# A change to a kernel

A Trainium2 kernel in raw Bass. Each change is traced through the code before it is run; then its result is given, and at the end why.

## The inputs

From the reference program:

~~~python
D_MODEL = 2048
BATCH = 1
SEQ = 256
DEPTH = 2
CHUNK = 64
N_LEFT_CHUNKS = 8
BAND = (N_LEFT_CHUNKS + 1) * CHUNK
A_HEADS = 16
A_HEAD_DIM = 64
A_WIDTH = A_HEADS * A_HEAD_DIM
MAX_REL = 128
N_REL = 2 * MAX_REL + 1
S5_WIDTH = D_MODEL // 2
S5_GROUP = 16
S5_GROUPS = S5_WIDTH // S5_GROUP
S5_STATE = 64
DT_MIN = 0.001
DT_MAX = 0.1
C_HEADS = 16
C_HEAD_DIM = 128
C_WIDTH = C_HEADS * C_HEAD_DIM
Q_BLOCK = 128
EVEN_MIX = A_WIDTH + S5_WIDTH
W_IN_EVEN = 3 * A_WIDTH + S5_WIDTH + A_WIDTH + S5_WIDTH
W_IN_ODD = 3 * C_WIDTH + C_WIDTH + C_HEADS
N_EVEN = (DEPTH + 1) // 2
N_ODD = DEPTH // 2
EPS = 1e-6
N_EVEN_2 = (DEPTH + 1) // 2
N_ODD_2 = DEPTH // 2
NORM_EPS = 1e-6
NEG_INF = -1e30
FORCE_SCORE = 1e30
TINY = 1e-30
D_A = D_MODEL
A_DK = 128
A_HEADS_2 = D_A // 128
A_DV = D_A // A_HEADS_2
A_QK = A_HEADS_2 * A_DK
A_CHUNK = 64
D_B = D_MODEL
B_HEADS = 16
B_DH = D_B // B_HEADS
B_KV = 4
B_HPG = B_HEADS // B_KV
B_KVW = B_KV * B_DH
CMP_LEN = 32
CMP_STRIDE = 16
SEL_LEN = 64
def setup_inputs(seed=0):
    out = dict(first_inputs(seed))
    for name, value in second_inputs(seed + 1).items():
        if name != "x":
            out[name + "_2"] = value
    return out
def setup_inputs(seed=0):
    import zlib
    import numpy as np
    out = dict(_drawn_inputs(seed))
    spreads = {}
    factors = {'norm_even_g': 3.808,
     's5_lambda_re': 64.0,
     's5_lambda_im': 33.88,
     's5_log_dt': 34.128,
     's5_b_re': 47.48,
     's5_b_im': 48.336,
     's5_c_re': 47.368,
     's5_c_im': 48.808,
     'w_glu': 3.265,
     'b_glu': 33.26,
     'norm_odd_g': 8.0}
    for name, (base, spread) in spreads.items():
        noise = np.random.default_rng([zlib.crc32(name.encode()), seed]).standard_normal(out[name].shape)
        drawn = base * np.exp(spread * noise) if base else spread * noise
        out[name] = __import__('jax').numpy.asarray(drawn.astype(out[name].dtype))
    for name, factor in factors.items():
        out[name] = (out[name] * factor).astype(out[name].dtype)
    return out
~~~

## The kernel

This version passes the check below. Parts that the changes do not touch are left out, as marked.

~~~python
from contextlib import ExitStack
import math
import numpy as np
import concourse.bass as bass
from concourse import mybir
F32 = mybir.dt.float32
U32 = mybir.dt.uint32
ALU = mybir.AluOpType
ACT = mybir.ActivationFunctionType
AX_X = mybir.AxisListType.X
P = 128
T = 256
D = 2048
KT = D // P
# ... lines 15 to 22 left out
HEADS = 16
# ... lines 24 to 52 left out
def columns(spec):
    out, at = {}, 0
    for name, width in spec:
        out[name] = (at, width)
        at += width
    return out, at
PARAMS, N_PARAMS = columns([
    ("g_even", KT), ("g_odd", KT), ("g_final", KT), ("g_even2", KT), ("g_odd2", KT), ("g_final2", KT),
    ("lam_re", 32), ("lam_im", 32), ("log_dt", 32), ("d_skip", PAIRS), ("b_glu", PAIRS),
    ("b_forget", 1), ("lb", HEADS), ("gain", HEADS), ("pe_k", CMP_LEN), ("pe_v", CMP_LEN),
    ("rg", RGB * 16)])
RG_COLS = dict(w=0, b=4, ba=5, bi=6, lam=7)
# ... lines 65 to 71 stand in the diff
        self.base, self.n, self.i, self.per = 0, 0, 0, 0
    def mark(self, instruction):
        instruction.then_inc(self.sem, 1)
        self.n += 1
        return instruction
    def settle(self):
        self.eng.wait_ge(self.sem, self.base + self.i * self.per + self.n)
# ... lines 79 to 83 left out
class Load:
    def __init__(self, slot, src, width, freed, others=0):
        self.slot, self.src, self.width, self.freed, self.others = slot, src, width, freed, others
class Phase:
    def __init__(self, turns, units, loads, scratch=()):
        self.turns, self.units, self.loads, self.scratch = turns, units, loads, scratch
class Fast:
    def __init__(self, ph, pairs, kh, first, one_set=False):
        self.ph, self.pairs, self.kh, self.first, self.one_set = ph, pairs, kh, first, one_set
# ... lines 93 to 96 left out
def plan(phases):
    units = 0
# ... lines 99 to 124 left out
def program(nc, a, out):
    with ExitStack() as ctx:
        def sb(name, shape, dt=F32):
            return ctx.enter_context(nc.sbuf_tensor(name, shape, dt))
        def signal(name):
            s = ctx.enter_context(nc.semaphore(name))
            signals.append(s)
            return s
        signals = []
        psum = ctx.enter_context(nc.psum_tensor("psum", [P, 8, 512], F32))
        bank = [psum[:, n, :] for n in range(8)]
# ... lines 136 to 141 left out
        def pcol(name, a0=0, width=None):
            c, w = PARAMS[name]
            return par[:, c + a0:c + a0 + (w - a0 if width is None else width)]
        def ccol(name, a0=0, width=None):
            c, w = CONSTS[name]
            return con[:, c + a0:c + a0 + (w - a0 if width is None else width)]
        ident, ones = ccol("ident"), ccol("ones")
        ssq = sb("ssq", [P, T])
        rstd = sb("rstd", [P, T])
# ... lines 151 to 167 left out
        wide_a = sb("wide_a", [P, 8, T])
# ... lines 169 to 183 left out
        def tiles(name, n):
            return lambda i: a[name][ds(i, 1), n].rearrange("a p n -> (a p) n")
        even1 = Phase(PAIRS, 6, [Load(n, tiles("w_even1", n), SLOT, n + 1) for n in range(4)] +
                      [Load(6, None, 0, 6, 2)] +
                      [Load(n, tiles("w_even1", n), SLOT, n + 1) for n in range(4, 6)])
        glu = Phase(1, 8, [Load(n, tiles("w_glu", n), SLOT, 2 * n + 2) for n in range(4)])
        def four(name, slots):
# ... lines 191 to 197 stand in the diff
        hgrn = Phase(HEADS, 14, [Load((0, 1, 2, 4)[n], tiles("w_hgrn", n), SLOT, (6, 7, 13, 14)[n]) for n in range(4)],
                     (3,))
        gates = Phase(1, 1, [Load(3, tiles("w_gates", 0), KT * 3 * HEADS + P - 3 * HEADS, 1)])
        cmp_in = Phase(GROUPS, 2, [Load((5, 6)[n], tiles("w_cmp_in", n), SLOT, n + 1) for n in range(2)])
        cmp_w1 = Phase(1, 4, [Load((4, 2, 3, 6)[n], tiles("w_cmp1", n), SLOT, n + 1) for n in range(4)] +
                       [Load(9, tiles("w_cmp2", 0), 2 * P, 4)])
        nsa = Phase(GROUPS, 42, [Load(n % 4, tiles("w_nsa", n), SLOT, 7 * (n // 2) + 6 + n % 2) for n in range(12)],
                    (5, 6))
        out3 = Phase(8, 14, four("w_out3", (0, 1, 2, 3)), (5, 6, 8, 9))
        rg = Phase(RGB, 14, [Load(n, tiles("w_rg", n), SLOT, (6, 7, 13, 14)[n]) for n in range(4)] +
                   [Load(7, tiles("w_rgg", 0), 8 * P, 11)])
        first, rest = four("w_out4", (0, 1, 2, 3)), [Load(8 + n, tiles("w_out4b", n), 8 * P, 7 * n + 7)
                                                     for n in range(2)]
        out4 = Phase(4, 14, [first[0], first[1], rest[0], first[2], first[3], rest[1]])
        phases = plan([even1, glu, out1, forget, odd1, out2, hgrn, cmp_in, gates, cmp_w1, nsa, out3,
# ... lines 213 to 216 left out
        fast_odd = Fast(odd1, tuple((2 * n, 2 * n + 1, None) for n in range(4)), 8, 8, True)
# ... lines 218 to 223 left out
        def at(slot, c0, c1):
            if slot < RING:
                return ring[:, slot, c0:c1]
            if slot == 7:
                return ring[:, 6, HALF_SLOT + c0:HALF_SLOT + c1]
            return mix_flat[:, (20, 24)[slot - 8] * T + c0:(20, 24)[slot - 8] * T + c1]
# ... lines 230 to 265 left out
        sums_odd = [sums_in(mix_flat[:, 0:4 * 8 * P], 8)[:, f] for f in range(4)]
# ... lines 267 to 276 left out
        q_two, k_two, v_two, z_two, gate_two = w2, w5, w8, w6[:, 0, :, :], w6[:, 1, :, :]
# ... lines 278 to 283 left out
        raw, raw_last = mix[:, 16:32, :], mix[:, 0:16, :]
# ... lines 285 to 287 left out
        used = ctx.enter_context(nc.semaphore("used"))
# ... lines 289 to 293 left out
        def done(ph, i, unit):
            return ph.base + i * ph.units + unit
        def wait_load(pe, ph, i, n):
            ld = ph.loads[n]
            pe.wait_ge(landed[ld.slot], ld.land0 + i * ld.land_per)
        def tile(ph, n, t):
            return at(ph.loads[n].slot, t * P, (t + 1) * P)
        squares = signal("squares")
        ssq_ready = signal("ssq_ready")
        sum_ready = signal("sum_ready")
        rms_guess = signal("rms_guess")
# ... lines 305 to 310 stand in the diff
        sq_ready = signal("sq_ready")
        x_final = signal("x_final")
        sums_made, forms_made = signal("sums_made"), signal("forms_made")
        first_read, later_read = signal("first_read"), signal("later_read")
        q_ready, k_ready, v_ready = signal("q_ready"), signal("k_ready"), signal("v_ready")
        s_ready = signal("s_ready")
# ... lines 317 to 334 left out
        f_in, f_ln, f_cum, ck_ready = (signal(n) for n in ("f_in", "f_ln", "f_cum", "ck_ready"))
        cum_made = signal("cum_made")
# ... lines 337 to 366 left out
        nc_ = sb("neg_cum", [16, T])
        fl = wide_a[0:16, 0:4, :]
# ... lines 369 to 386 left out
        def after(n):
            return n + CREDIT
# ... lines 389 to 396 left out
        def _(sp):
            def fill(ph, ld, i, first):
# ... lines 399 to 412 left out
                else:
                    back, unit = ld.free_later
                    sp.wait_ge(used, ph.base + (i + back) * ph.units + unit)
                sp.dma_start(at(ld.slot, 0, ld.width), ld.src(i)).then_inc(landed[ld.slot], 16)
# ... lines 417 to 440 left out
        def _(pe):
# ... lines 442 to 450 left out
            def values(ph, i, n, dst, units=1):
# ... lines 452 to 456 left out
                mm.then_inc(used, units)
            def norm(out_n):
                pe.wait_ge(ssq_ready, after(out_n + 1))
                pe.matmul(bank[7][:, 0:T], ones, ssq[:, :], start=True, stop=False)
                pe.wait_ge(tail_squared, after(2 * out_n + 2))
                pe.matmul(bank[7][:, 0:T], ones, sq[:, 1, :], start=False, stop=True).then_inc(sum_ready, 1)
            def norm_pair(out_n):
                pe.wait_ge(ssq_ready, after(out_n + 1))
# ... lines 465 to 477 stand in the diff
                        pe.wait_ge(squares, after(k // 4 + 1))
                    mm = pe.matmul(bank[7][:, 0:T], ones, mix[:, k, :], start=k == 0, stop=k == KT - 1)
                mm.then_inc(sum_ready, 1)
            def block_products(f, i, q, act, sums, sums_needed, late=None, banks_free=(), hooks=(), begun=0,
                               tokens_out=False, last_form=None):
# ... lines 483 to 486 left out
                def run(unit, dst, weight, tokens, new, k0=0, k1=kh):
                    for j in range(k0, k1):
                        stationary, moving = (tokens(j), weight(j)) if tokens_out else (weight(j), tokens(j))
                        mm = pe.matmul(dst, stationary, moving, start=new and j == 0,
# ... lines 491 to 504 left out
                pe.wait_ge(first_read, after(2 * g))
# ... lines 506 to 511 left out
                pe.wait_ge(later_read, after(5 * g - 1))
                run(2, second, form(0), lambda j: sums[1][:, j], True, 0, upto)
                pe.wait_ge(later_read, after(5 * g))
# ... lines 515 to 530 left out
                pe.wait_ge(later_read, after(5 * g + 1))
                run(4, second, block(2), lambda j: sums[2][:, j], False)
                pe.wait_ge(first_read, after(2 * g + 1))
# ... lines 534 to 537 left out
                pe.wait_ge(later_read, after(5 * g + 2))
                run(6, second, form(2), lambda j: act(1, j, later), False)
                pe.wait_ge(sums_made, after(sums_needed))
                pe.wait_ge(later_read, after(5 * g + 3))
# ... lines 542 to 643 left out
            unscaled(lambda k: tile(even1, 0, k), bank[0][:, 0:T], raw, 0)
# ... lines 645 to 649 left out
                if b > 3:
                    pe.wait_ge(glu_t, after(b - 3))
                if b % 2 == 0:
                    wait_load(pe, glu, 0, b // 2)
                glu_block(b, 7 if b < 3 else 0, 8)
            pe.wait_ge(o_used, after(PAIRS))
# ... lines 656 to 663 stand in the diff
                s_base = 2 * PAIRS
                def scores():
                    k_pair = fast_odd.number(i, 1)
                    pe.wait_ge(first_read, after(2 * k_pair + 2))
                    pe.wait_ge(later_read, after(5 * k_pair + 5))
                    for e in range(2):
                        causal_scores(bank[3 + e], k_two[:, e, :], q_two[:, e, :]).then_inc(s_ready, 1)
# ... lines 671 to 673 left out
                def mix_values():
                    v_pair = fast_odd.number(i, 2)
                    pe.wait_ge(o_used, after(PAIRS + i))
                    pe.wait_ge(first_read, after(2 * v_pair + 2))
                    pe.wait_ge(later_read, after(5 * v_pair + 5))
                    for e in range(2):
                        pe.wait_ge(pt_used, after(s_base + 2 * i + e + 1))
                        o = bank[7][:, e * T:(e + 1) * T]
                        pe.matmul(o, v_two[:, e, 0:P], probT[:, e, 0:T], start=True, stop=False)
# ... lines 683 to 694 stand in the diff
                block_products(fast_odd, i, 1, of_h, sums_odd, 12)
                block_products(fast_odd, i, 2, of_h, sums_odd, 12, None, (), ((3, scores),), 0, True)
                block_products(fast_odd, i, 3, of_h, sums_odd, 12, None, (),
                               ((3, lambda: turn(0)), (4, lambda: turn(1)), (6, mix_values)))
            two_heads(0, True)
            with pe.Fori(1, TWO_HEADS) as i:
# ... lines 701 to 732 left out
            def attend(j):
                v_pair = fast_h.number(j, 1)
                pe.wait_ge(att_ready, after(j + 1))
                pe.wait_ge(first_read, after(2 * v_pair + 2))
                pe.wait_ge(later_read, after(5 * v_pair + 5))
# ... lines 738 to 755 left out
            def head(i, first, second=False):
                f_pair = fast_h.number(i, 0)
                if first:
# ... lines 759 to 766 left out
                    pe.wait_ge(first_read, after(2 * f_pair + 2))
                    values(hgrn, 0, 2, bank[0])
                    pe.wait_ge(later_read, after(5 * f_pair + 5))
# ... lines 770 to 785 left out
            pe.wait_ge(first_read, after(2 * last_pair + 2))
# ... lines 787 to 789 left out
            pe.wait_ge(later_read, after(5 * last_pair + 5))
# ... lines 791 to 833 left out
            def all_read(i, q):
                g = fast_nsa.number(i, q)
                pe.wait_ge(first_read, after(2 * g + 2))
                pe.wait_ge(later_read, after(5 * g + 5))
# ... lines 838 to 885 left out
            def rg_block(i, first):
# ... lines 887 to 897 left out
                def plain(n, dst, units):
# ... lines 899 to 901 left out
                    mm.then_inc(used, units)
# ... lines 903 to 920 left out
        def _(s):
            st = Steps(s, step_sem["act"])
            def norm(n, loaded=True):
                if not loaded:
                    st.mark(s.activation(unused[:, :], ccol("ones", 0, 1), ACT.Abs_reciprocal_sqrt))
                st.settle()
                s.wait_ge(sum_ready, after(n + 1))
                s.activation(rstd[:, :], bank[7][:, 0:T], ACT.Abs_reciprocal_sqrt, bias=ccol("eps"), scale=1.0 / D)\
                    .then_inc(rms_guess, 1)
            def norm_pair():
# ... lines 931 to 933 left out
                s.activation(rstd[:, :], nv, ACT.Abs_reciprocal_sqrt).then_inc(rms_guess, 1)
                s.wait_ge(final_mean, after(1))
                s.activation(sq[:, 0, :], ssq[:, :], ACT.Abs_reciprocal_sqrt).then_inc(final_guess, 1)
            def keep_raw(block, g, dst):
                s.activation(dst, block, ACT.Copy, scale=g).then_inc(raw_ready, 1)
            def first_reads(f, i, q, dst, added=None, between=None):
                n_pair = f.number(i, q)
                s.wait_ge(used, done(f.ph, i, 7 * q + 1))
                s.wait_ge(later_read, after(5 * n_pair - 1))
                s.activation(kept, bank[f.bank(q)][:, 0:P], ACT.Copy).then_inc(first_read, 1)
                if between is not None:
                    between()
                s.wait_ge(used, done(f.ph, i, 7 * q + 5))
                if added is not None:
                    s.wait_ge(x_added, after(added))
                s.activation(dst[:, 0, 0:P], bank[f.bank(q)][:, 0:P], ACT.Copy).then_inc(first_read, 1)
            def block_reads(f, turns, first, x_before, tail=None, g=None, x_raw=None, scaled=None,
                            between=None):
# ... lines 952 to 960 left out
                def turn(n, final, between=None):
                    i = first + n
                    for q in range(2):
# ... lines 964 to 967 left out
                        if final and q:
                            for c in range(2):
# ... lines 970 to 978 left out
                                if scaled is not None:
                                    square = s.activation(sq_scaled[:, c, :], one(x, k), ACT.Square,
                                                          scale=scaled[:, k])
# ... lines 982 to 1003 left out
            s.activation(s5t[:, 0, :], pcol("log_dt"), ACT.Exp).then_inc(s5_act, 1)
            s.wait_ge(sp_in, after(1))
            st.mark(s.activation(rgt[:, 1, :], rgt[:, 0, :], ACT.Exp, scale=-1.0))
            s.activation(lbt[:, 1, :], lbt[:, 0, :], ACT.Exp).then_inc(sp_exp, 1)
            s.wait_ge(s5_mid, after(1))
            s.activation(s5[:, 0, 0:32], s5t[:, 1, :], ACT.Exp).then_inc(s5_act, 1)
# ... lines 1010 to 1019 left out
            with s.Fori(0, PAIRS) as i:
                s.wait_ge(used, done(even1, i, 1))
                s.wait_ge(first_scaled, after(1))
                s.wait_ge(y_used, after(i))
                s.activation(uT[:, :], bank[0][:, 0:T], ACT.Copy).then_inc(u_ready, 1)
                s.wait_ge(used, done(even1, i, 2))
                s.activation(qT[:, :], bank[1][:, 0:T], ACT.Copy, scale=64 ** -0.5).then_inc(q_ready, 1)
# ... lines 1027 to 1033 left out
                s.wait_ge(used, done(even1, i, 3))
                s.activation(kT[:, :], bank[0][:, 0:T], ACT.Copy).then_inc(k_ready, 1)
                s.wait_ge(used, done(even1, i, 4))
                s.activation(vN[:, :], bank[1][:, 0:T], ACT.Copy).then_inc(v_ready, 1)
# ... lines 1038 to 1041 left out
                s.wait_ge(used, done(even1, i, 5))
                s.activation(gate[:, :], bank[0][:, 0:T], ACT.Tanh, scale=0.5).then_inc(za_tanh, 1)
                for e in range(2):
                    s.wait_ge(pt_ready, after(2 * i + e + 1))
                    s.activation(probT[:, e, :], bank[HEAD_BANKS[e]][:, 0:384], ACT.Copy).then_inc(pt_used, 1)
                s.wait_ge(used, done(even1, i, 6))
                s.activation(sq[:, 0, :], bank[1][:, 0:T], ACT.Tanh, scale=0.5).then_inc(zb_tanh, 1)
                s.wait_ge(gelu_in, after(i + 1))
                s.activation(sq[:, 1, :], w4[:, 1, :], ACT.Tanh, scale=GELU_S).then_inc(gelu_t, 1)
            for b in range(8):
                s.wait_ge(used, done(glu, 0, b + 1))
                s.wait_ge(glu_mixed, after(b - 1))
                s.activation(sq[:, b % 2, :], bank[GLU_BANKS[b % 4]][:, 0:T], ACT.Tanh, bias=bgh[:, b:b + 1], scale=0.5)\
# ... lines 1055 to 1060 stand in the diff
            s.activation(fl[:, 3, :], fl[:, 2, :], ACT.Ln, bias=ccol("ones", 0, 1)[0:16, :]).then_inc(f_ln, 1)
            def two_heads(i, first):
                if not first:
                    first_reads(fast_odd, i, 0, q_two)
                first_reads(fast_odd, i, 1, k_two)
                first_reads(fast_odd, i, 2, v_two)
                for e in range(2):
                    s.wait_ge(m_ready, after(2 * PAIRS + 2 * i + e + 1))
                    exps(score[:, e, :], prob[:, e, :], [nmax[:, e, t:t + 1] for t in range(2)],
                         [psums[:, e, t:t + 1] for t in range(2)], P ** -0.5).then_inc(e_ready, 1)
                z_pair = fast_odd.number(i, 3)
                s.wait_ge(used, done(odd1, i, 22))
                s.wait_ge(later_read, after(5 * z_pair - 1))
                s.activation(kept, bank[0][:, 0:P], ACT.Copy).then_inc(first_read, 1)
                for e in range(2):
                    s.wait_ge(pt_ready, after(2 * PAIRS + 2 * i + e + 1))
                    s.activation(probT[:, e, :], bank[5 + e][:, 0:384], ACT.Copy).then_inc(pt_used, 1)
                s.wait_ge(used, done(odd1, i, 26))
                s.activation(z_two[:, 0, 0:P], bank[0][:, 0:P], ACT.Copy).then_inc(first_read, 1)
                s.wait_ge(first_read, after(2 * z_pair + 2))
                s.wait_ge(later_read, after(5 * z_pair + 5))
                s.activation(gate_two, z_two, ACT.Tanh, scale=0.5).then_inc(z_tanh, 1)
# ... lines 1083 to 1086 left out
            block_reads(fast2, 4, 0, 8, 1, g_both, raw_last, pcol("g_final"))
            norm_pair()
            def gate_of(j):
                g_pair = fast_h.number(j, 1)
                s.wait_ge(first_read, after(2 * g_pair + 2))
                s.wait_ge(later_read, after(5 * g_pair + 5))
                s.wait_ge(hq_used, after(j + 1))
                s.activation(gate[:, :], value_gate[:, 1, :], ACT.Tanh, scale=0.5).then_inc(hg_tanh, 1)
            def mixed(j):
                s.wait_ge(ht_ready, after(j + 1))
                s.activation(mix[:, ds(j, 1), :].rearrange("p a t -> p (a t)"), bank[4][:, 0:T], ACT.Copy,
                             scale=lbt[:, 3, ds(j, 1)]).then_inc(h_mixed, 1)
# ... lines 1099 to 1123 left out
            def guess_of():
                st.settle()
                s.activation(stat[:, 2, :, 0], stat[:, 1, :, 0], ACT.Exp, scale=-0.5).then_inc(ho_guess, 1)
            def forget_exp(i):
                s.wait_ge(hf_in, after(i + 1))
                s.activation(w2[:, 1, :], w2[:, 0, :], ACT.Exp, scale=-1.0).then_inc(hf_exp, 1)
            def query_gate(i):
                s.wait_ge(later_read, after(5 * fast_h.number(i, 0) + 5))
                s.wait_ge(hg_used, after(i))
                s.activation(gate[:, :], fq[:, 1, :], ACT.Tanh, scale=0.5).then_inc(hq_tanh, 1)
            def forget_logs(i):
                s.wait_ge(hf_split, after(i + 1))
                st.mark(s.activation(w8[:, 0, :], w4[:, 0, :], ACT.Ln))
                s.activation(w8[:, 1, :], w4[:, 1, :], ACT.Ln, scale=1.0 / SPLIT).then_inc(hf_ln, 1)
# ... lines 1138 to 1142 left out
            def decays_high(i):
                s.wait_ge(span_ready, after(12 * i + 12))
                s.activation(wide_b[:, 4:8, :], wide_a[:, 4:8, :], ACT.Exp).then_inc(decay_ready, 1)
            def first_head():
# ... lines 1147 to 1150 left out
                s.wait_ge(used, done(hgrn, 0, 8))
                s.activation(value_gate[:, 0, :], bank[0][:, 0:T], ACT.Copy).then_inc(first_read, 2)
                decays_low(0)
                s.wait_ge(used, done(hgrn, 0, 14))
                s.activation(value_gate[:, 1, :], bank[1][:, 0:T], ACT.Copy).then_inc(later_read, 5)
# ... lines 1156 to 1158 left out
            def head(i, second):
# ... lines 1160 to 1167 left out
                def between():
# ... lines 1169 to 1188 left out
            def keep_inputs(i):
                for n in range(2):
                    s.wait_ge(used, done(cmp_in, i, n + 1))
                    s.activation(wide_b[:, ds(i + 4 * n, 1), :].rearrange("p a t -> p (a t)"), bank[n][:, 0:T],
                                 ACT.Copy).then_inc(ckv_ready, 1)
# ... lines 1194 to 1197 left out
            s.wait_ge(used, done(gates, 0, 1))
# ... lines 1199 to 1201 left out
            for n in range(2):
                s.wait_ge(used, done(cmp_w1, 0, 2 * n + 2))
# ... lines 1204 to 1206 left out
            def keep_turned(i, e):
# ... lines 1208 to 1210 left out
                for b in range(2):
                    s.activation(probT[:, b, :], bank[5 + b][:, 0:384], ACT.Copy).then_inc(pt_used, 1)
# ... lines 1213 to 1221 left out
            def gates_of(i, q, heads):
                g = fast_nsa.number(i, q)
                s.wait_ge(first_read, after(2 * g + 2))
                s.wait_ge(later_read, after(5 * g + 5))
                for e in heads:
                    s.wait_ge(z_used, after(g_base + 4 * i + e - 1))
                    s.activation(head_gate[e % 2][:, :], zs[e // 2][:, e % 2, :], ACT.Tanh, scale=0.5).then_inc(z_tanh, 1)
            def keep_compressed():
                s.wait_ge(c_out, after(1))
                s.activation(Kc[:, :], bank[4][:, 0:GROUPS * NCMP], ACT.Copy).then_inc(c_kept, 1)
# ... lines 1232 to 1254 left out
            def root(i):
                s.wait_ge(rg_v, after(i + 1))
                s.activation(w6[:, 0, :, :], w3[:, :, :], ACT.Sqrt, scale=0.25).then_inc(rg_s, 1)
            def rg_block(i, first):
# ... lines 1259 to 1262 left out
                if not first:
                    first_reads(fast_rg, i, 0, xpad[:, :, 4:T + 4], None, lambda: root(i - 1))
                    s.wait_ge(used, done(rg, i, 8))
                    s.wait_ge(later_read, after(5 * z_pair - 1))
                    s.activation(kept, bank[3][:, 0:P], ACT.Copy).then_inc(first_read, 1)
# ... lines 1268 to 1274 left out
                s.activation(w5[:, :, :], w5[:, :, :], ACT.Exp, scale=-1.0).then_inc(rg_log, 1)
                s.wait_ge(rg_mixed, after(i))
                if not first:
                    s.wait_ge(used, done(rg, i, 12))
                    s.activation(z_rg[:, 0, 0:P], bank[3][:, 0:P], ACT.Copy).then_inc(first_read, 1)
# ... lines 1280 to 1286 left out
                s.wait_ge(first_read, after(2 * z_pair + 2))
                s.wait_ge(later_read, after(5 * z_pair + 5))
                s.activation(z_gate, z_rg, ACT.Tanh, scale=0.5).then_inc(rgg_tanh, 1)
# ... lines 1290 to 1297 left out
        def _(g):
# ... lines 1299 to 1302 left out
            with g.Fori(0, PAIRS) as i:
                for t in range(4):
# ... lines 1305 to 1307 left out
                    g.tensor_tensor(states5(t, 1), w9[:, 0, :], w8[:, 1, :], ALU.subtract).then_inc(state_ready, 1)
            g.wait_ge(con_in, 16)
            g.wait_ge(cum_made, after(1))
            g.dma_start(cum_row, nc_[:, :]).then_inc(cum_out, 16)
            g.wait_ge(cum_out, 16)
            rows = cum_row.rearrange("(e n) t -> n e t", e=2)
            g.dma_start(cum_two, rows[0:1].to_broadcast([P, 2, T])).then_inc(cum_in, 16)
# ... lines 1315 to 1323 left out
            with g.Fori(0, TWO_HEADS - 1) as i:
                masks(i)
                g.wait_ge(ck_ready, after(4 * i + 4))
                g.dma_start(cum_two, rows[ds(i + 1, 1)].to_broadcast([P, 2, T])).then_inc(cum_in, 16)
            masks(TWO_HEADS - 1)
            def high_spans(i):
# ... lines 1330 to 1338 left out
                g.tensor_tensor(dv[:, :, 0, :], last, bv[:, :, 0, :], ALU.subtract).then_inc(span_ready, 1)
# ... lines 1340 to 1390 left out
        def _(v):
            st = Steps(v, step_sem["dve"])
            def then(instruction):
                st.mark(instruction)
                st.settle()
# ... lines 1396 to 1413 left out
            def scale(x_raw, first=None):
                for k, n in ((0, 1), (1, 1), (2, 2), (4, 2), (6, 2), (8, 4), (12, 4)):
                    v.tensor_tensor(h[:, k:k + n, :], x_raw[:, k:k + n, :],
                                    rstd[:, :].unsqueeze(1).to_broadcast([P, n, T]), ALU.mult).then_inc(h_ready, n)
                    if k == 6 and first is not None:
                        v.wait_ge(used, done(first, 0, 1))
                        v.tensor_tensor(bank[0][:, 0:T], bank[0][:, 0:T], rstd[:, :], ALU.mult)\
                            .then_inc(first_scaled, 1)
            def sums(dst, lo, hi, before, only=range(4)):
                at_ = lambda x, n: x[:, :, n * P:(n + 1) * P]
                for n in only:
                    if n == 0:
                        ins = v.tensor_tensor(dst[0], at_(lo, 1), at_(hi, 1), ALU.add)
                    elif n == 1:
                        v.wait_ge(sums_made, after(before + 1))
                        ins = v.tensor_tensor(dst[1], dst[0], at_(lo, 0), ALU.subtract)
                    elif n == 2:
                        ins = v.tensor_tensor(dst[2], at_(lo, 1), at_(lo, 0), ALU.subtract)
                    else:
                        v.wait_ge(sums_made, after(before + 2))
                        ins = v.tensor_tensor(dst[3], at_(hi, 0), dst[1], ALU.subtract)
                    ins.then_inc(sums_made, 1)
            def three_forms(f, i, q, first=False):
# ... lines 1437 to 1439 left out
                if not first:
                    v.wait_ge(used, done(f.ph, i, 7 * q - 4))
# ... lines 1442 to 1454 left out
            def fourth_form(f, i, q, first=False):
# ... lines 1456 to 1459 left out
                if not first:
                    v.wait_ge(used, done(f.ph, i, 7 * q - 1))
# ... lines 1462 to 1470 left out
            def first_sum(f, i, q):
                g = f.number(i, q)
                v.wait_ge(used, done(f.ph, i, 7 * q + 2))
                v.wait_ge(first_read, after(2 * g + 1))
                v.wait_ge(later_read, after(5 * g))
                v.tensor_tensor(part_b, bank[f.bank(q) + 1][:, 0:P], kept, ALU.add).then_inc(later_read, 1)
            def two_sums(f, i, q, dst):
                g = f.number(i, q)
                second, third = (bank[f.bank(q) + n][:, 0:P] for n in (1, 2))
                v.wait_ge(used, done(f.ph, i, 7 * q + 4))
                v.tensor_tensor(part_c, second, kept, ALU.add).then_inc(later_read, 1)
                v.wait_ge(later_read, after(5 * g + 2))
                v.tensor_tensor(dst[:, 1, P:T], third, part_c, ALU.add).then_inc(later_read, 1)
            def three_sums(f, i, q, dst):
                first_sum(f, i, q)
                two_sums(f, i, q, dst)
            def fourth_sum(f, i, q, dst):
                v.wait_ge(used, done(f.ph, i, 7 * q + 6))
                v.tensor_tensor(dst[:, 0, P:T], bank[f.bank(q) + 1][:, 0:P], kept, ALU.add).then_inc(later_read, 1)
            def fifth_sum(f, i, q, dst):
                v.wait_ge(used, done(f.ph, i, 7 * q + 7))
                v.tensor_tensor(dst[:, 1, 0:P], bank[f.bank(q) + 2][:, 0:P], part_b, ALU.add).then_inc(later_read, 1)
            def combine(f, i, q, more, block, tail, between=None, scaled=False, final=False, early=None):
# ... lines 1494 to 1514 left out
                if final:
                    v.wait_ge(first_read, after(2 * g + 2))
                    v.wait_ge(later_read, after(5 * g + 4))
# ... lines 1518 to 1524 left out
                    v.wait_ge(later_read, after(5 * g + 5))
# ... lines 1526 to 1533 left out
                v.wait_ge(first_read, after(2 * g + 2))
                v.wait_ge(later_read, after(5 * g + 5))
# ... lines 1536 to 1579 left out
            v.tensor_tensor(g_both[:, :], pcol("g_final"), pcol("g_even2"), ALU.mult).then_inc(g_made, 1)
# ... lines 1581 to 1583 left out
            v.tensor_tensor(lbt[:, 0, :], pcol("lb"), pcol("lb"), ALU.subtract).then_inc(sp_in, 1)
# ... lines 1585 to 1616 left out
            for k in range(KT):
                if k % 4 == 0:
                    v.wait_ge(x_in[k // 4], 16)
                v.tensor_scalar(raw[:, k, :], x[:, k, :], pcol("g_even", k, 1), None, ALU.mult).then_inc(raw_ready, 1)
# ... lines 1621 to 1653 left out
            with v.Fori(0, PAIRS) as i:
# ... lines 1655 to 1695 left out
                for e in range(2):
                    bias = ring[:, 6, 512 + e * T:768 + e * T]
# ... lines 1698 to 1728 left out
                st.settle()
# ... lines 1730 to 1734 left out
            for b in range(8):
# ... lines 1736 to 1741 left out
                    fourth_form(fast1, 0, 0, True)
                if b % 4 == 3:
                    v.wait_ge(used, glu.base)
                    v.wait_ge(glu_mixed, after(b + 1))
                    sums([m[:, b - 3:b + 1, :] for m in sums1], mix[:, b - 3:b + 1, :], mix[:, b + 5:b + 9, :], b - 3)
            add_out(fast1, 4, 0, 0)
# ... lines 1748 to 1771 stand in the diff
                    three_sums(fast_odd, i, 0, q_two)
                    three_forms(fast_odd, i, 1)
# ... lines 1774 to 1781 stand in the diff
                three_sums(fast_odd, i, 2, v_two)
                v.wait_ge(ck_ready, after(4 * i + 4))
                for e in range(2):
                    v.wait_ge(s_ready, after(base + e + 1))
                    apart(v)
                    masked_max(bank[3 + e], forget_mask[:, e, :], score[:, e, :],
                               [stat[:, 0, t, e:e + 1] for t in range(2)])
                    st.settle()
                    v.tensor_scalar(nmax[:, e, :], stat[:, 0, :, e], -P ** -0.5, None, ALU.mult).then_inc(m_ready, 1)
                three_forms(fast_odd, i, 3)
                fourth_sum(fast_odd, i, 2, v_two)
# ... lines 1793 to 1796 left out
                fifth_sum(fast_odd, i, 2, v_two)
                fourth_form(fast_odd, i, 3)
                three_sums(fast_odd, i, 3, z_two)
# ... lines 1800 to 1828 left out
            def from_raw(ph, unit, dst, src, sem, times):
                v.wait_ge(used, done(ph, 0, unit))
                v.tensor_tensor(dst, src[:, 0:T], rstd[:, :], ALU.mult).then_inc(sem, times)
            def forget_in(i, raw=False):
                f_pair = fast_h.number(i, 0)
                v.wait_ge(first_read, after(2 * f_pair + 2))
                if not raw:
                    v.wait_ge(later_read, after(5 * f_pair + 4))
# ... lines 1837 to 1852 left out
                v.tensor_tensor_scan(w5[:, 1, :], ccol("chunk"), w5[:, 0, :], 0.0, ALU.mult, ALU.add)\
# ... lines 1854 to 1911 left out
            def two_forms(i, q, first=False):
# ... lines 1913 to 1916 left out
                else:
                    v.wait_ge(used, done(hgrn, i, 7 * q - 4))
# ... lines 1919 to 1921 left out
                v.tensor_tensor(t2, b22, t1, ALU.subtract).then_inc(forms_made, 2)
            def new_block():
                (b11, b21, b12, b22), _ = pieces(fast_h, 0)[0]
                v.tensor_tensor(b12, b12, b22, ALU.subtract).then_inc(block_made, 1)
            def last_form(i):
                v.wait_ge(used, done(hgrn, i, 6))
                (b11, b21, b12, b22), (t2, t1, t4) = pieces(fast_h, 1)[0]
                v.tensor_tensor(t4, b21, t2, ALU.subtract).then_inc(last_form_made, 1)
            def value_block(i):
                (b11, b21, b12, b22), _ = pieces(fast_h, 1)[0]
                v.wait_ge(forms_made, after(2 * fast_h.number(i, 1) + 2))
                v.tensor_tensor(b12, b12, b22, ALU.subtract).then_inc(value_block_made, 1)
            def first_pair_last(i):
                v.wait_ge(forms_made, after(2 * fast_h.number(i, 0) + 2))
                v.wait_ge(used, done(hgrn, i, -1))
                (b11, b21, b12, b22), (t2, t1, t4) = pieces(fast_h, 0)[0]
                v.tensor_tensor(t4, b21, t2, ALU.subtract).then_inc(first_pair_form, 1)
# ... lines 1939 to 2021 left out
            v.tensor_tensor(t2, b22, t1, ALU.subtract).then_inc(forms_made, 1)
            for n in range(2):
# ... lines 2024 to 2027 left out
                if n == 0:
                    then(v.tensor_tensor(b12, b12, b22, ALU.subtract))
                    v.wait_ge(used, done(cmp_w1, 0, 1))
# ... lines 2031 to 2127 left out
            def convolve(i):
                x_pair = fast_rg.number(i, 0)
                v.wait_ge(first_read, after(2 * x_pair + 2))
                v.wait_ge(later_read, after(5 * x_pair + 5))
# ... lines 2132 to 2223 left out
def shape_constants():
    c = np.zeros((P, N_CONSTS), np.float32)
    def put(name, value):
        at, width = CONSTS[name]
        c[:, at:at + width] = value
    put("half_pi", math.pi / 2)
    put("ident", np.eye(P))
    put("ones", 1.0)
    q = np.arange(P)[:, None]
    far = np.concatenate([q - np.arange(P)[None, :], P + q - np.arange(T)[None, :]], 1)
    put("alibi", np.where(far >= 0, -far, FAR))
    put("causal", np.where(far >= 0, 0.0, NEG))
    last = CMP_STRIDE * np.arange(NCMP)[None, :] + CMP_LEN - 1
    far = np.concatenate([q - last, P + q - last], 1)
    put("alibi_c", np.where(far >= 0, -far, np.where(far[:, [0, NCMP]].repeat(NCMP, 1) >= 0, FAR, 0.0)))
    put("seen_c", far >= 0)
    put("slopes", 2.0 ** (-8.0 * np.arange(1, HEADS + 1) / HEADS))
    put("time", np.arange(T))
    key, query = np.arange(P)[:, None] % TB, np.arange(TB)[None, :]
    levels = []
    for lv in range(NEAR - 1):
        m = 1 << lv
        levels.append((key // (2 * m) == query // (2 * m)) & (key // m % 2 == 0) & (query // m % 2 == 1))
    levels.append(key == query)
# ... lines 2248 to 2253 stand in the diff
        return np.reshape(v, (width, P)).T
    def cut(w, first, width=P):
        b = w[:, first:first + width]
        return b.reshape(-1, P, width).transpose(1, 0, 2).reshape(P, -1)
    def series(w, firsts):
        return np.stack([np.stack([cut(w, f) for f in turn]) for turn in firsts])
    def packed(w, blocks, ktiles, turns):
        b = np.stack([cut(w, P * n) for n in range(blocks)])
        b = b.reshape(turns, blocks // turns, P, ktiles, P).transpose(0, 1, 3, 2, 4)
        b = b.reshape(turns, -1, TILES, P, P).transpose(0, 1, 3, 2, 4)
        return np.ascontiguousarray(b.reshape(turns, -1, P, TILES * P))
    par = np.zeros((P, N_PARAMS), np.float32)
    def put(name, value):
        at, width = PARAMS[name]
        par[:, at:at + width] = value
    put("g_even", col(i["norm_even_g"][0], KT))
    put("g_odd", col(i["norm_odd_g"][0], KT))
    put("g_final", col(i["final_norm_g"], KT))
    put("g_even2", col(i["norm_w_2"][0], KT))
# ... lines 2273 to 2291 left out
    bc = np.zeros((PAIRS, P, 4, P), np.float32)
# ... lines 2293 to 2302 left out
    halves = i["odd_w_out_2"][0].reshape(RGB, 2, P, D).transpose(1, 0, 2, 3)
    most, rest = (halves[:, s].reshape(-1, D) for s in (slice(0, 8), slice(8, RGB)))
    we, wo, w2 = i["w_in_even"][0], i["w_in_odd"][0], i["even_w_in_2"][0]
    out = dict(
        xT=np.ascontiguousarray(i["x"][0].T).reshape(KT, P, T), params=par, consts=shape_constants(),
        rel=np.ascontiguousarray(rel), s5_bc=bc.reshape(PAIRS, P, 4 * P),
        w_even1=series(we, [[3072 + P * n, P * n, 1024 + P * n, 2048 + P * n, 4096 + P * n, 5120 + P * n]
# ... lines 2310 to 2316 stand in the diff
        w_hgrn=series(w2, [[2048 + P * n, P * n, 4096 + P * n, 6144 + P * n] for n in range(HEADS)]),
        w_gates=np.pad(cut(w2, 13312, 48), ((0, 0), (0, P - 48)))[None, None],
        w_cmp_in=series(w2, [[10240 + P * n, 10752 + P * n] for n in range(GROUPS)]),
        w_cmp1=np.stack([i[f"cmp_w1_{c}_2"][0].reshape(2, TILES, P, P)[half].transpose(1, 0, 2).reshape(P, -1)
                         for c in "kv" for half in range(2)])[None],
        w_cmp2=np.concatenate([i["cmp_w2_k_2"][0], i["cmp_w2_v_2"][0]], 1)[None, None],
# ... lines 2323 to 2325 left out
        w_out3=np.concatenate([blocks(half) for half in i["even_w_out_2"][0].reshape(2, D, D)]),
        w_rg=series(i["odd_w_in_2"][0], [[256 * n, 256 * n + P, 2560 + 256 * n, 2560 + 256 * n + P]
                                         for n in range(RGB)]),
        w_rgg=np.stack([i["rg_w_a_2"][0], i["rg_w_i_2"][0]], 1)
        .reshape(RGB, 2, 2, P, 2, P).transpose(0, 3, 1, 4, 2, 5).reshape(RGB, 1, P, 8 * P),
        w_out4=blocks(most),
        w_out4b=blocks(rest).reshape(4, 2, 2, P, 4 * P).transpose(0, 1, 3, 2, 4).reshape(4, 2, P, 8 * P),
    )
    return {k: np.ascontiguousarray(v) for k, v in out.items()}
# ... lines 2335 to 2344 left out
~~~

## The check

Each version is built for the chip and then run in the instruction-level simulator with its race detector on. The run must end, and the outputs must be finite and agree with the reference within bounds. A version can fail by a data race, a semaphore race, a deadlock, NaN or inf, wrong values, a read of memory that it has not written, or a refusal by the build. The simulator fills memory that was never written with NaN and refuses most reads of bytes that still belong to an earlier tile.

## Change 1, to the kernel above

~~~diff
--- before.py
+++ after.py
@@ -65,7 +65,7 @@
 CONSTS, N_CONSTS = columns([
     ("half_pi", 1), ("eps", 1), ("ident", P), ("ones", P), ("alibi", 384), ("causal", 384), ("alibi_c", 2 * NCMP),
     ("seen_c", 2 * NCMP), ("slopes", HEADS), ("time", T), ("level", NEAR * TB),
-    ("chunk", T)])
+    ("chunk", T), ("pick", HEADS)])
 class Steps:
     def __init__(self, eng, sem):
         self.eng, self.sem = eng, sem
@@ -191,7 +191,7 @@
             return [Load(slots[n], tiles(name, n), SLOT, (6, 7, 13, 14)[n]) for n in range(4)]
         pairs4 = ((0, 1, None), (2, 3, None))
         out1 = Phase(4, 14, four("w_out1", (0, 1, 2, 3)), (5, 6))
-        forget = Phase(1, 1, [Load(7, tiles("w_forget", 0), KT * HEADS, 1)])
+        forget = Phase(1, 0, [Load(7, tiles("w_forget", 0), KT * 2 * HEADS, 7)])
         odd1 = Phase(TWO_HEADS, 28, [Load(n % 4, tiles("w_odd1", n), SLOT, 7 * (n // 2) + 6 + n % 2) for n in range(8)],
                      (5, 6))
         out2 = Phase(4, 14, four("w_out2", (0, 1, 2, 3)), (5, 6))
@@ -305,6 +305,7 @@
         raw_ready, first_scaled = signal("raw_ready"), signal("first_scaled")
         tail_added, tail_squared = signal("tail_added"), signal("tail_squared")
         g_made = signal("g_made")
+        f_parts, f_kept, f_sum = signal("f_parts"), signal("f_kept"), signal("f_sum")
         pair_mean, final_mean, final_guess = signal("pair_mean"), signal("final_mean"), signal("final_guess")
         h_ready = signal("h_ready")
         x_added = signal("x_added")
@@ -465,13 +466,13 @@
                 pe.matmul(bank[7][:, 0:T], ones, ssq[:, :], start=True, stop=True)
                 pe.matmul(bank[7][:, T:2 * T], ones, square_sum[:, 0, :], start=True, stop=True)\
                     .then_inc(sum_ready, 1)
-            def unscaled(stationary, dst, x_raw, raw_from, between=None, place=4):
+            def unscaled(stationary, dst, x_raw, raw_from, between=None, place=4, units=1):
                 for k in range(KT):
                     pe.wait_ge(raw_ready, after(raw_from + k + 1))
                     mm = pe.matmul(dst, stationary(k), x_raw[:, k, :], start=k == 0, stop=k == KT - 1)
                     if between is not None and k == place:
                         between()
-                mm.then_inc(used, 1)
+                mm.then_inc(used, units)
             def norm_of_squares():
                 for k in range(KT):
                     if k % 4 == 0:
@@ -656,8 +657,16 @@
             pe.wait_ge(glu_t, after(5))
             out_proj(fast1, 4, 0, range(8), range(8, 16), sums1, 8, (4, glu_mixed, after(8), 4, 1),
                      ((glu_t, after(7)),))
+            wait_load(pe, odd1, 0, 0)
+            pe.wait_ge(first_read, after(2 * fast_odd.first))
+            unscaled(lambda k: tile(odd1, 0, k), bank[3][:, 0:T], raw, KT, lambda: norm(0), 4, 6)
             wait_load(pe, forget, 0, 0)
-            unscaled(lambda k: at(7, k * HEADS, (k + 1) * HEADS), bank[6][0:HEADS, 0:T], raw, KT, lambda: norm(0))
+            for k in range(KT):
+                t = k % 4
+                mm = pe.matmul(bank[6][32 * t:32 * t + 32, 0:T], at(7, 2 * k * HEADS, 2 * (k + 1) * HEADS), raw[:, k, :],
+                               start=k < 4, stop=k >= KT - 4)
+                if k >= KT - 4:
+                    mm.then_inc(f_parts, 1)
             def of_h(half, j, cols):
                 return h[:, 8 * half + j, cols]
             def two_heads(i, first):
@@ -683,12 +692,14 @@
                         mm = pe.matmul(o[:, P:T], v_two[:, e, P:T], probT[:, e, T:T + P], start=False, stop=True)
                     mm.then_inc(o_ready, 1)
                 if first:
-                    for e in range(2):
-                        wait_load(pe, odd1, 0, e)
-                        for k in range(KT):
-                            mm = pe.matmul(bank[3 + e][:, 0:T], tile(odd1, e, k), raw[:, k, :], start=k == 0,
-                                           stop=k == KT - 1)
-                        mm.then_inc(used, 1 if e else 6)
+                    wait_load(pe, odd1, 0, 1)
+                    pe.wait_ge(later_read, after(5 * fast_odd.first))
+                    for k in range(KT):
+                        mm = pe.matmul(bank[4][:, 0:T], tile(odd1, 1, k), raw[:, k, :], start=k == 0, stop=k == KT - 1)
+                    mm.then_inc(used, 1)
+                    pe.wait_ge(f_kept, after(1))
+                    pe.matmul(bank[6][0:HEADS, T:2 * T], ccol("pick"), wide_a[:, 4, :], start=True, stop=True)\
+                        .then_inc(f_sum, 1)
                     pe.wait_ge(h_ready, after(2 * KT))
                 else:
                     block_products(fast_odd, i, 0, of_h, sums_odd, 12)
@@ -1055,6 +1066,8 @@
                     .then_inc(glu_t, 1)
             block_reads(fast1, 4, 0, 0, 0, pcol("g_odd"), raw)
             norm(1)
+            s.wait_ge(f_parts, after(4))
+            s.activation(wide_a[:, 4, :], bank[6][:, 0:T], ACT.Copy).then_inc(f_kept, 1)
             s.wait_ge(f_in, after(1))
             st.mark(s.activation(fl[:, 2, :], fl[:, 1, :], ACT.Exp, scale=-1.0))
             st.settle()
@@ -1748,24 +1761,27 @@
             rms(1)
             scale(raw)
             v.wait_ge(h_ready, after(2 * KT))
-            sums(sums_odd, h[:, 0:8, :], h[:, 8:16, :], 8)
-            v.wait_ge(used, done(forget, 0, 1))
-            then(v.tensor_tensor(fl[:, 0, :], bank[6][0:HEADS, 0:T], rstd[0:HEADS, :], ALU.mult))
-            then(v.tensor_scalar(fl[:, 0, :], fl[:, 0, :], pcol("b_forget")[0:16, :], None, ALU.add))
-            v.scalar_tensor_tensor(fl[:, 1, :], fl[:, 0, :], -1.0, fl[:, 0, :], ALU.mult, ALU.max).then_inc(f_in, 1)
+            sums(sums_odd, h[:, 0:8, :], h[:, 8:16, :], 8, range(2))
             v.sem_inc(forms_made, 2)
             three_forms(fast_odd, 0, 1)
+            sums(sums_odd, h[:, 0:8, :], h[:, 8:16, :], 8, range(2, 4))
             for e in range(2):
                 v.wait_ge(used, done(odd1, 0, 6 + e))
                 copied = v.tensor_tensor(q_two[:, e, :], bank[3 + e][:, 0:T], rstd[:, :], ALU.mult)
                 copied.then_inc(later_read if e else first_read, 5 if e else 2)
+            first_sum(fast_odd, 0, 1)
             fourth_form(fast_odd, 0, 1)
-            v.wait_ge(f_ln, after(1))
-            then(v.tensor_scalar(fl[:, 1, :], fl[:, 0, :], 0.0, None, ALU.min))
-            then(v.tensor_tensor(fl[:, 2, :], fl[:, 3, :], fl[:, 1, :], ALU.subtract))
-            then(v.tensor_scalar(fl[:, 2, :], fl[:, 2, :], P ** 0.5, None, ALU.mult))
-            v.tensor_tensor_scan(nc_[:, :], ccol("ones", 0, 1)[0:16, :].to_broadcast([16, T]), fl[:, 2, :], 0.0,
-                                 ALU.mult, ALU.add).then_inc(cum_made, 1)
+            v.wait_ge(f_sum, after(1))
+            then(v.tensor_tensor(fl[:, 0, :], bank[6][0:HEADS, T:2 * T], rstd[0:HEADS, :], ALU.mult))
+            then(v.tensor_scalar(fl[:, 0, :], fl[:, 0, :], pcol("b_forget")[0:16, :], None, ALU.add))
+            v.scalar_tensor_tensor(fl[:, 1, :], fl[:, 0, :], -1.0, fl[:, 0, :], ALU.mult, ALU.max).then_inc(f_in, 1)
+            def forget_sums():
+                v.wait_ge(f_ln, after(1))
+                then(v.tensor_scalar(fl[:, 1, :], fl[:, 0, :], 0.0, None, ALU.min))
+                then(v.tensor_tensor(fl[:, 2, :], fl[:, 3, :], fl[:, 1, :], ALU.subtract))
+                then(v.tensor_scalar(fl[:, 2, :], fl[:, 2, :], P ** 0.5, None, ALU.mult))
+                v.tensor_tensor_scan(nc_[:, :], ccol("ones", 0, 1)[0:16, :].to_broadcast([16, T]), fl[:, 2, :], 0.0,
+                                     ALU.mult, ALU.add).then_inc(cum_made, 1)
             def two_heads(i, first, last):
                 base = 2 * PAIRS + 2 * i
                 if not first:
@@ -1774,8 +1790,12 @@
                     fourth_sum(fast_odd, i, 0, q_two)
                     fifth_sum(fast_odd, i, 0, q_two)
                     fourth_form(fast_odd, i, 1)
-                three_sums(fast_odd, i, 1, k_two)
+                if not first:
+                    first_sum(fast_odd, i, 1)
+                two_sums(fast_odd, i, 1, k_two)
                 three_forms(fast_odd, i, 2)
+                if first:
+                    forget_sums()
                 fourth_sum(fast_odd, i, 1, k_two)
                 fifth_sum(fast_odd, i, 1, k_two)
                 fourth_form(fast_odd, i, 2)
@@ -2248,6 +2268,7 @@
     put("level", np.concatenate(levels, 1))
     put("chunk", np.arange(T) % CHUNK != 0)
     put("eps", EPS)
+    put("pick", np.tile(np.eye(2 * HEADS)[:, 0:HEADS], (4, 1)))
     return c
 def lay_out(i):
     def col(v, width):
@@ -2310,7 +2331,8 @@
                             for n in range(PAIRS)]),
         w_glu=packed(i["w_glu"][0], 8, 8, 1),
         w_out1=blocks(i["w_out_even"][0]),
-        w_forget=cut(wo, 8192, HEADS)[None, None],
+        w_forget=np.pad(cut(wo, 8192, HEADS).reshape(P, KT, HEADS), ((0, 0), (0, 0), (0, HEADS)))
+        .reshape(1, 1, P, -1),
         w_odd1=series(wo, [[D * m + P * (n + TWO_HEADS * e) for m in range(4) for e in range(2)]
                            for n in range(TWO_HEADS)]),
         w_out2=blocks(i["w_out_odd"][0]),
~~~

### Trace

1. Hunks in order.
- CONSTS: new column block `pick`, 16 wide.
- Phase `forget`: units 1 to 0, slot 7 load now KT * 2 * HEADS = 512 columns, freed at 7.
- Signals `f_parts`, `f_kept`, `f_sum` added.
- `unscaled`: takes `units`, added to `used`.
- PE before `two_heads`: odd1 tile 0 product into bank 3 with `used` += 6, `norm(0)` inside it; then the forget product in four 32-partition parts of bank 6, each part ending in `f_parts`.
- PE in `two_heads(0, True)`: only bank 4 remains, then a `pick` product into bank[6][0:16, T:2T], `f_sum`.
- ACT: copies bank 6 to wide_a[:, 4, :], `f_kept`, before the `f_in` wait.
- DVE head: `sums` split in two, `first_sum(fast_odd, 0, 1)` moved early, the forget arithmetic and `f_in` moved later, the scan put in `forget_sums`.
- DVE `two_heads`: `first_sum` skipped when first, `forget_sums()` after `three_forms(…, 2)`.
- Host: `pick` values, `w_forget` padded to 32 columns per k tile.

2. The count of `used`. Before: forget gave 1 on its own base, then odd1 gave 6 and 1. Now forget has 0 units, so by the sum of units odd1 starts at forget's base. `unscaled(..., norm(0), 4, 6)` brings odd1.base+6, and bank 4's `mm.then_inc(used, 1)` brings +7. The DVE copies wait for `done(odd1, 0, 6 + e)`, which are 6 and 7. The load is freed at 7, after the forget products on the same PE queue. Whether `plan` accepts a free point beyond a phase's own units stands in lines left out. The counts agree.

3. Does bank 3 still hold the last pair of out1 when PE writes it? fast1 has 4 turns of 2 pairs, each giving `first_read` 2: 16 in all. `pe.wait_ge(first_read, after(2 * fast_odd.first))` with first = 8 asks for 16, so ACT's reads of that pair's first bank are complete. Bank 4 waits for `later_read` 40, the five reads of all 8 pairs. Closed by these two waits.

4. The four parts in bank 6. k = 0..3 start, one per quadrant t = 0..3; k = 12..15 stop. Output is bank[6][32t:32t+32, 0:T], stationary [128, 32] from columns 32k to 32k+32, moving raw[:, k, :] [128, 256]. The Trainium skill's PSUM page says `first_mm` clears the bank only on the quadrants written, so the four groups do not clear one another. It permits different column tiles in one bank; all use the full row range. Columns 16..31 of each stationary tile are zero padding, so all 128 partitions that ACT copies are written. PE has already waited for raw up to 2·KT in `unscaled`. `f_parts` reaches 4 with matmuls completing in order.

5. The `pick` product. `np.tile(np.eye(32)[:, 0:16], (4, 1))` is [128, 16], one at row 32t+j, column j. `pick.T @ wide_a[:, 4, :]` sums the four parts for head j. PE waits for `f_kept` 1, so both the wide_a bytes and ACT's bank 6 read are complete. Its `start=True` clears bits of a group already stopped. DVE reads after `f_sum`. `fl` is wide_a[0:16, 0:4], disjoint from index 4. The const write is in the host hunk. The data path is right.

6. DVE's split sums. `range(2)` makes sums_made 9 and 10; n = 1 waits for 9. Then `range(2, 4)` makes 11 and 12; n = 3 waits for 10. Can PE read sums[1] or sums[2] early? For pair 9 (first 8, q = 1), PE waits `later_read` after(5 * 9 - 1) = 44 before the printed product with sums[1]. Only the e = 1 copy lifts 40 to 45, and it is issued after all four sums on the strict FIFO of DVE. No fault shows here.

7. Now the moved `first_sum(fast_odd, 0, 1)`. Its waits, with g = 9:
`v.wait_ge(used, done(f.ph, i, 7 * q + 2))`: odd1.base + 9.
`v.wait_ge(first_read, after(2 * g + 1))`: 19.
`v.wait_ge(later_read, after(5 * g))`: 45, given by the e = 1 copy just before.
So who makes `first_read` 19? The value stands at 16 after out1. The e = 0 copy on DVE adds 2: 18. The next increment is in ACT's `first_reads(fast_odd, 0, 1, k_two)`: `s.activation(kept, bank[f.bank(q)][:, 0:P], ACT.Copy).then_inc(first_read, 1)`. CREDIT does not change this, since `after` adds it to every such wait and step 3's count of 16 uses the same offset.

8. Where is that ACT instruction in ACT's stream? Contiguous in hunk and text: `norm(1)`; wait `f_parts` 4; copy with `f_kept`; `s.wait_ge(f_in, after(1))`; Exp; `st.settle()`; Ln with `f_ln`; then `def two_heads`, whose body, run later for i = 0, has the `first_reads` for q = 1. No `first_reads` for fast_odd lies before the `f_in` wait. ACT therefore cannot bring `first_read` to 19 until `f_in` is 1.

9. Who raises `f_in`? The single line in the DVE stream: `v.scalar_tensor_tensor(fl[:, 1, :], ...).then_inc(f_in, 1)`. In the new order DVE runs: copies e = 0, 1; `first_sum(fast_odd, 0, 1)`; `fourth_form(fast_odd, 0, 1)`; `v.wait_ge(f_sum, after(1))`; the two forget ops; then `f_in`. Instructions after a wait on one queue do not pass it.

10. By hand: PE finishes bank 3, forget and bank 4; ACT copies the parts, `f_kept` = 1; PE makes `f_sum` = 1, then pair 9's first units, so `used` can reach odd1.base+9. DVE stands at `first_read` ≥ 19 with 18. ACT stands at `f_in` ≥ 1 with 0. DVE needs ACT's `kept` copy; ACT needs DVE's `f_in`. PE could help only by raising one of these two, and it raises neither. Could another engine supply `first_read`? Pool's printed lines raise none, and one extra increment would break the counts of 2 per pair used everywhere. In the old order `f_in` came before the copies and `first_sum` came only inside `two_heads`, so no cycle existed.

11. Remaining: `forget_sums` waits for `f_ln` after `two_sums`. ACT gives `f_ln` before its `two_heads`, so that wait alone would be met. `cum_made` then feeds Pool, `ck_ready` and the score step, all later. Bank 6's next use follows `m_ready`, after DVE has read it. Nothing earlier than the cycle fails.

12. Weighing: the parts, the pick sum and the counts hold. The certain fault on every schedule is the circular wait between DVE's `first_sum` (first_read 19) and ACT's `f_in` wait. Neither engine can advance, so the forecast is a hang during the first odd turn, before any value is compared.

Verdict before the run: it deadlocks (chance of passing: 3 in 100).

### Result

The version deadlocked.

~~~text
DeadlockException: Deadlock detected!
simulate(): machine quiescent with 43 timeline(s) still parked — deadlock:
  core 0 I-1746: parked on SemWait { wait: SyncWait { sync_type: semaphore, id: 141, ant_name: Some("later_read"), wait_mode: sem_ge_imm, wait_value: Some(58), wait_reg: None }, receive_overhead_ns: 29 }
  core 0 I-233: parked on SemWait { wait: SyncWait { sync_type: semaphore, id: 110, ant_name: Some("used"), wait_mode: sem_ge_imm, wait_value: Some(125), wait_reg: None }, receive_overhead_ns: 0 }
  core 0 I-7230: parked on SemWait { wait: SyncWait { sync_type: semaphore, id: 175, ant_name: Some("f_in"), wait_mode: sem_ge_imm, wait_value: Some(13), wait_reg: None }, receive_overhead_ns: 8 }
[cut]
~~~

## Trying a fix

Steps 7 to 10 found this fault. With CREDIT 12, `f_in` 13 is ACT's wait for 1, and `later_read` 58 is PE's wait for 46, which the stalled `first_sum(fast_odd, 0, 1)` must give. It has to follow `f_in`. DVE's own line is likely in the cut.

~~~diff
--- before.py
+++ after.py
@@ -1770,5 +1770,4 @@
                 copied = v.tensor_tensor(q_two[:, e, :], bank[3 + e][:, 0:T], rstd[:, :], ALU.mult)
                 copied.then_inc(later_read if e else first_read, 5 if e else 2)
-            first_sum(fast_odd, 0, 1)
             fourth_form(fast_odd, 0, 1)
             v.wait_ge(f_sum, after(1))
@@ -1776,4 +1775,5 @@
             then(v.tensor_scalar(fl[:, 0, :], fl[:, 0, :], pcol("b_forget")[0:16, :], None, ALU.add))
             v.scalar_tensor_tensor(fl[:, 1, :], fl[:, 0, :], -1.0, fl[:, 0, :], ALU.mult, ALU.max).then_inc(f_in, 1)
+            first_sum(fast_odd, 0, 1)
             def forget_sums():
                 v.wait_ge(f_ln, after(1))
~~~

DVE now raises `f_in` before it waits for `first_read` 19, so ACT can reach its `kept` copy. `f_sum` needs the parts, ACT's copy and the PE work ahead of it, bank 4's product included, none of which needs `first_sum`. `fourth_form` again precedes `first_sum`, as in the passing kernel, and the increments keep their number and order. The remaining risk is a second fault hidden behind the hang, in the padded forget weights, in `plan`, or in the late scan. The printed counts speak against it. Chance of passing: 88 in 100.

The patched version passed the check.

The run confirms that no other failure lay behind the hang; the patched version was not run on a chip. The patch cures the fault. It moves `first_sum(fast_odd, 0, 1)` behind the `f_sum` wait and the forget arithmetic up to `f_in`, still ahead of `two_heads`. The rest of the change stays. Another place to mend is ACT, with its `f_in` wait put behind its `kept` copy of that pair.

## Why change 1 failed

The rule comes from the code's waits and, for order on each engine, the Trainium skill's TensorE page: ACT and DVE are strict FIFO, so a wait holds back every increment behind it. Before the change, DVE raised `f_in` ahead of the copies and called `first_sum` for this pair only inside `two_heads`, so ACT was always past its own wait in time. A chip would hang too (not run).

The trace in hindsight. The forecast of a deadlock was right and for the real cause. Steps 7 to 9 decided it, and they hold.

Step 11's "Bank 6's next use follows `m_ready`" rests on left-out PE lines. Step 2 leaves the free point of `forget` to the unprinted `plan`; the patched version keeps that load, so the build and the simulator accept it. That version also keeps the four parts, the pick sum and the split sums, which settles steps 4 to 6 in the simulator only, and not each hunk alone.

To carry over. When a change moves a waiting step earlier on one in-order engine, or an increment later, find who makes the increment that the step waits for, then check every wait ahead of that increment on the other engine against increments now issued after the waiting step.
